# A change to a kernel

A Trainium2 kernel in Tile for eight cores. Each change is traced through the code before it is run; then its result is given, and at the end why.

## The inputs

From the reference program:

~~~python
D_MODEL = 1024
BATCH = 1
SEQ = 1024
DEPTH = 2
CHUNK = 64
N_META = 16
N_A_LAYERS = DEPTH // 2
N_B_LAYERS = DEPTH - N_A_LAYERS
GDN_HEADS = 8
GDN_HEAD_DIM = 128
GDN_WIDTH = GDN_HEADS * GDN_HEAD_DIM
CONV_WIDTH = 4
SB_HEADS = 16
SB_HEAD_DIM = 64
SB_WIDTH = SB_HEADS * SB_HEAD_DIM
SB_BLOCK = 128
D_FF = -(-(8 * D_MODEL) // (3 * 256)) * 256
GDN_IN_COLS = 4 * GDN_WIDTH + 2 * GDN_HEADS
EPS = 1e-6
kernel_name = "yoco_gdn_stickbreaking_hybrid"
_drawn_inputs = setup_float32
def setup_float32(seed: int = 0) -> dict:
    key = jax.random.key(0)
    ks = jax.random.split(key, 20)
    f32 = jnp.float32
    dense = lambda k, shape, fan_in: jax.random.normal(k, shape, f32) * (fan_in ** -0.5)
    gain = lambda k, shape: 1.0 + 0.02 * jax.random.normal(k, shape, f32)
    dt = jnp.exp(jax.random.uniform(ks[5], (N_A_LAYERS, GDN_HEADS), f32, math.log(1e-3), math.log(1e-1)))
    return {
        "x": jax.random.normal(ks[0], (BATCH, SEQ, D_MODEL), f32),
        "meta_tokens": jax.random.normal(ks[1], (N_META, D_MODEL), f32),
        "gdn_norm_g": gain(ks[2], (N_A_LAYERS, D_MODEL)),
        "gdn_w_in": dense(ks[3], (N_A_LAYERS, D_MODEL, GDN_IN_COLS), D_MODEL),
        "gdn_conv_w": dense(ks[4], (N_A_LAYERS, CONV_WIDTH, 3 * GDN_WIDTH), CONV_WIDTH),
        "gdn_a_log": jnp.log(jax.random.uniform(ks[6], (N_A_LAYERS, GDN_HEADS), f32, 1.0, 16.0)),
        "gdn_dt_bias": dt + jnp.log(-jnp.expm1(-dt)),
        "gdn_onorm_g": gain(ks[7], (N_A_LAYERS, GDN_HEAD_DIM)),
        "gdn_w_out": dense(ks[8], (N_A_LAYERS, GDN_WIDTH, D_MODEL), GDN_WIDTH),
        "kv_norm_g": gain(ks[9], (D_MODEL,)),
        "w_kv": dense(ks[10], (D_MODEL, 2 * SB_WIDTH), D_MODEL),
        "sb_norm_g": gain(ks[11], (N_B_LAYERS, D_MODEL)),
        "sb_w_q": dense(ks[12], (N_B_LAYERS, D_MODEL, SB_WIDTH), D_MODEL),
        "sb_w_o": dense(ks[13], (N_B_LAYERS, SB_WIDTH, D_MODEL), SB_WIDTH),
        "ffn_norm_g": gain(ks[14], (DEPTH, D_MODEL)),
        "ffn_w_gate_up": dense(ks[15], (DEPTH, D_MODEL, 2 * D_FF), D_MODEL),
        "ffn_w_down": dense(ks[16], (DEPTH, D_FF, D_MODEL), D_FF),
        "final_norm_g": gain(ks[17], (D_MODEL,)),
    }
def setup_float32(seed=0):
    import zlib
    import numpy as np
    out = dict(_drawn_inputs(seed))
    spreads = {}
    factors = {'gdn_onorm_g': 4.438,
     'kv_norm_g': 5.395,
     'sb_norm_g': 8.0,
     'ffn_norm_g': 3.021,
     'final_norm_g': 2.872}
    for name, (base, spread) in spreads.items():
        noise = np.random.default_rng([zlib.crc32(name.encode()), seed]).standard_normal(out[name].shape)
        drawn = base * np.exp(spread * noise) if base else spread * noise
        out[name] = __import__('jax').numpy.asarray(drawn.astype(out[name].dtype))
    for name, factor in factors.items():
        out[name] = (out[name] * factor).astype(out[name].dtype)
    return out
def setup_inputs():
    return {k: jnp.asarray(v).astype(jnp.bfloat16) for k, v in setup_float32(0).items()}
~~~

## The kernel

This version passes the check below. Parts that the changes do not touch are left out, as marked.

~~~python
from contextlib import ExitStack
import numpy as np
import concourse.bass as bass
import concourse.tile as tile
from concourse import mybir
from concourse.kernels.custom_comms.mesh import (
    tile_mesh_allgather_device,
    tile_mesh_alltoall_device,
)
FP = mybir.dt.float32
BF = mybir.dt.bfloat16
HF = mybir.dt.float16
AF = mybir.ActivationFunctionType
OP = mybir.AluOpType
D = 1024
L = 1152
NC_ = 9
EPS = 1e-6
DFF = 2816
GROUPS = [list(range(8))]
ASC = 1.0 / 16.0
NSLOT = 9
NSLOT2 = 7
DBG = 0
LNEXP = "natural_log_exp_and_others"
MANUAL = {mybir.EngineType.Activation}
def input_shard_spec():
    ax = ("core_a", "core_b", "hbm")
    return {"gdn_a_log": (None, ax), "gdn_dt_bias": (None, ax)}
# ... lines 30 to 47 left out
def kernel(tc, ins, outs):
    nc = tc.nc
    V, S, P, PE, SP = nc.vector, nc.scalar, nc.gpsimd, nc.tensor, nc.sync
# ... lines 51 to 56 left out
    with tc.sbuf_pool(name="per", bufs=1) as per, tc.sbuf_pool(name="ring", bufs=1) as ringp, ExitStack() as top:
        c16 = per.tile([128, 11, 128], HF, name="c16")
        c32 = per.tile([128, 3, 128], FP, name="c32")
# ... lines 60 to 70 left out
        epst = per.tile([128, 1], FP, name="epst")
        V.memset(epst[:], EPS)
        mhalf = per.tile([128, 6], FP, name="mhalf")
        V.memset(mhalf[:], -0.5)
        hA = per.tile([128, 8, 130], FP, name="hA")
        hB = per.tile([128, 8, 130], FP, name="hB")
        snd1 = per.tile([128, 8, 130], HF, name="snd1")
        rcv1 = per.tile([128, 8, 130], HF, name="rcv1")
        def dump(ap):
            with tc.sbuf_pool(name="dbg", bufs=1) as dp:
                t = dp.tile([128, 1024], BF, name="dbgt")
                V.tensor_copy(t[:].rearrange("p (a b) -> p a b", b=128) if len(ap.shape) == 3 else t[:], ap)
                SP.dma_start(out=out[0, 0:128, :], in_=t[:])
        def slot(pool, tag, nbuf, src_list, cols, nk, gate):
            t = pool.tile([128, 4096], BF, name=tag, tag=tag, bufs=nbuf)
            v = t[:, 0 : nk * cols].rearrange("p (k c) -> p k c", c=cols)
            if gate is not None:
                P.tensor_copy(v[0:1, 0, 0:1], gate)
            for dst, src in src_list:
                SP.dma_start(out=v[:, dst[0] : dst[1], dst[2] : dst[3]], in_=src)
            return v
        ring1 = (ringp, "wsl", NSLOT)
        def load_rows(ring, w, b0, nb, gate=None):
            slots = []
            for b in range(b0, b0 + nb, 4):
                n = min(4, b0 + nb - b)
                srcs = [((0, n, 0, 1024), w[b * 128 : (b + n) * 128, :].rearrange("(k p) c -> p k c", p=128))]
                slots.append(slot(*ring, srcs, 1024, 4, gate))
            return slots
        def load_cols(ring, w, c0, ncols, gate=None, step=512):
            r = []
            for c in range(c0, c0 + ncols, step):
                r.append(slot(*ring, [((0, 8, 0, step), w[:, c : c + step].rearrange("(k p) c -> p k c", p=128))], step, 8, gate))
            return r
        def load_gu(ring, w, j0, j1, gate=None):
            r = []
            for j in range(j0, j1):
                srcs = [
                    ((0, 8, 0, 256), w[:, j * 256 : (j + 1) * 256].rearrange("(k p) c -> p k c", p=128)),
                    ((0, 8, 256, 512), w[:, DFF + j * 256 : DFF + (j + 1) * 256].rearrange("(k p) c -> p k c", p=128)),
                ]
                r.append(slot(*ring, srcs, 512, 8, gate))
            return r
        with tc.sbuf_pool(name="gdn", bufs=1, side="right") as g, tc.psum_pool(name="gps", bufs=1) as pp, ExitStack() as st:
# ... lines 115 to 117 left out
            def psf(tag, nb):
                return pp.tile([128, 512], FP, name=tag, tag=tag, bufs=nb)
            def pj_():
                return psf("pj", 2)
            def iv_():
                return psf("iv", 4)
            def psh(dt=HF, tag="pj", nb=2):
                return pp.tile([128, 1024], dt, name=tag + "h", tag=tag, bufs=nb)
            wi = ins["gdn_w_in"]
            def wcols(c0, n, pid):
                return wi[0, :, bass.ds(pid * n + c0, n)].rearrange("(k p) c -> p k c", p=128)
            w_raw = g1.tile([128, 4, 8, 128], BF, name="w_raw")
            w_ab = g1.tile([128, 8, 2], BF, name="w_ab")
            xs = [g1.tile([128, 2, 1024], BF, name="xs%d" % i) for i in range(5)]
            vst = g1.tile([32, 128], BF, name="vst")
            vst2 = g1.tile([64, 128], BF, name="vst2")
            sc = g.tile([128, 2], BF, name="sc")
            onb = g1.tile([128, 128], BF, name="onb")
            xo = xs[4][:, 1, :]
            xm = g1.tile([16, 128], BF, name="xm")
# ... lines 138 to 141 left out
            for i in range(1, 5):
                n = 2 if i < 4 else 1
                t0 = (2 * i - 1) * 128
                SP.dma_start(out=xs[i][:, 0:n, :], in_=ins["x"][0, t0 : t0 + n * 128, :].rearrange("(t p) d -> p t d", p=128))
                if i == 2:
                    for u in range(2):
                        SP.dma_start(out=w_ab[:, :, u : u + 1], in_=wcols(4096 + 8 * u, 1, pid_s))
                if i == 1:
                    S.dma_start(out=c32[:], in_=c32_d[:, :].rearrange("p (a b) -> p a b", b=128))
            P.dma_start(out=vst[0:8, :], in_=ins["gdn_norm_g"][0, :].rearrange("(k p) -> k p", p=128))
            P.dma_start(
                out=vst[8:20, :],
                in_=ins["gdn_conv_w"][0].rearrange("i (a c) -> (i a) c", c=1024)[:, bass.ds(pid_p * 128, 128)],
            )
            P.dma_start(out=sc[:, 0:1], in_=ins["gdn_a_log"][0:1, 0:1].partition_broadcast(128))
            P.dma_start(out=sc[:, 1:2], in_=ins["gdn_dt_bias"][0:1, 0:1].partition_broadcast(128))
            for part in (1, 0, 2, 3):
                SP.dma_start(out=w_raw[:, part], in_=wcols(part * 1024, 128, pid_s))
            SP.dma_start(out=c16[:, 2:11, :], in_=c16_d[:, 256:1408].rearrange("p (a b) -> p a b", b=128))
            SP.dma_start(out=onb[:], in_=ins["gdn_onorm_g"][0:1, :].partition_broadcast(128))
            for n, (nm, row) in enumerate(
                [("ffn_norm_g", 0), ("ffn_norm_g", 1), ("kv_norm_g", None), ("sb_norm_g", 0), ("final_norm_g", None)]
            ):
                src = ins[nm][:] if row is None else ins[nm][row, :]
                SP.dma_start(out=vst2[n * 8 : (n + 1) * 8, :], in_=src.rearrange("(k p) -> k p", p=128))
            SP.dma_start(out=xo, in_=ins["x"][0, bass.ds(pid_s * 128, 128), :])
            SP.dma_start(out=xm[:], in_=ins["meta_tokens"][bass.ds(pid_s * 2, 2), :].rearrange("t (k p) -> (t k) p", p=128))
            ident_b = g1.tile([128, 128], BF, name="ident_b")
            V.tensor_copy(ident_b[:], ident)
            S.preload_act_table_set(LNEXP)
            xT = g1.tile([128, 8, L], BF, name="xT")
            ssq = g.tile([128, NC_], FP, name="ssq")
            rs = g.tile([128, NC_], FP, name="rs")
            rb = [g1.tile([128, 384], FP, name="rb%d" % i) for i in range(3)]
            ab = g.tile([128, NC_, 2], FP, name="ab")
            Wab = g1.tile([128, 8, 2], HF, name="Wab")
            W = w_raw.bitcast(HF) if hasattr(w_raw, "bitcast") else w_raw[:].bitcast(HF)
            diag = g1.tile([128, 12, 128], HF, name="diag")
            gv = g1.tile([128, 20], FP, name="gv")
            def scale_w(part):
                for k in range(8):
                    if part == 2:
                        S.mul(W[:, part, k, :], w_raw[:, part, k, :], gv[:, k : k + 1])
                    else:
                        V.tensor_scalar(W[:, part, k, :], w_raw[:, part, k, :], gv[:, k : k + 1], None, op0=OP.mult)
            def ab_mm(t):
                pa = iv_()
                for k in range(8):
                    PE.matmul(pa[:, 0:2], xT[:, k, t * 128 : (t + 1) * 128], Wab[:, k, :], start=k == 0, stop=k == 7)
                V.tensor_copy(ab[:, t, :], pa[:, 0:2])
            for ti, t in enumerate((1, 0, 2, 3, 4, 5, 6, 7, 8)):
# ... lines 193 to 198 left out
                junk = g1.tile([128, 1024], BF, name="junk", tag="junk", bufs=1)
                S.activation(junk[:], xt, AF.Square, accum_out=ssq[:, t : t + 1])
                if ti == 4:
                    pv = iv_()[:].bitcast(BF)
                    PE.transpose(pv[:, 0:20], vst[0:20, :], ident_b[0:20, 0:20])
                    V.tensor_copy(gv[:], pv[:, 0:20])
# ... lines 205 to 215 left out
                if t % 3 == 2:
                    S.activation(rs[:, t - 2 : t + 1], ssq[:, t - 2 : t + 1], AF.Ln, bias=epst[:], scale=1.0 / D)
                    S.activation(rs[:, t - 2 : t + 1], rs[:, t - 2 : t + 1], AF.Exp, scale=-0.5)
                    pr = iv_()
                    for q in range(3):
                        c = t - 2 + q
                        PE.matmul(pr[:, q * 128 : (q + 1) * 128], rs[:, c : c + 1].to_broadcast([128, 128]), ident32, start=True, stop=True)
                    V.tensor_copy(rb[t // 3][:], pr[:, 0:384])
            ab_mm(8)
            V.tensor_tensor(ab[:], ab[:], rs[:].unsqueeze(2).to_broadcast([128, NC_, 2]), op=OP.mult)
            scale_w(2)
            scf = g.tile([128, 2], FP, name="scf")
            P.tensor_copy(scf[:], sc[:])
            beta = g.tile([128, NC_], FP, name="beta")
            betah = g.tile([128, NC_], FP, name="betah")
            spt = g.tile([128, 2, NC_], FP, name="spt")
            spa = g.tile([128, 2, NC_], FP, name="spa")
            V.tensor_scalar(spt[:, 0, :], ab[:, :, 0], scf[:, 1:2], None, op0=OP.add)
            V.tensor_scalar(spt[:, 1, :], ab[:, :, 1], -1.0, None, op0=OP.mult)
            S.activation(spa[:], spt[:], AF.Abs)
            S.activation(spa[:], spa[:], AF.Exp, scale=-1.0)
            S.activation(spa[:], spa[:], AF.Ln, bias=1.0)
            V.scalar_tensor_tensor(spt[:], spt[:], 0.0, spa[:], op0=OP.max, op1=OP.add)
            gg = g.tile([128, NC_], FP, name="gg")
            S.activation(beta[:], spt[:, 1, :], AF.Exp, scale=-1.0)
            nexpa = g.tile([128, 1], FP, name="nexpa")
            S.activation(nexpa[:], scf[:, 0:1], AF.Exp)
            V.tensor_scalar(gg[:], spt[:, 0, :], nexpa[:], -1.0, op0=OP.mult, op1=OP.mult)
            P.tensor_scalar(betah[:], beta[:], 0.5, None, op0=OP.mult)
            pG = iv_()
            PE.matmul(pG[:, 0:9], triu32, gg[:], start=True, stop=True)
            PE.matmul(pG[:, 16:25], ones32, gg[:], start=True, stop=True)
            GG = g.tile([128, 2, NC_], FP, name="GG")
            nG = g.tile([128, NC_], FP, name="nG")
# ... lines 250 to 252 left out
            eG = g.tile([128, NC_], FP, name="eG")
            eglG = g.tile([128, NC_], FP, name="eglG")
            egl = g.tile([128, NC_], FP, name="egl")
            S.activation(eG[:], GG[:, 0, :], AF.Exp)
            S.activation(egl[:], GG[:, 1, :], AF.Exp)
            eG16 = g.tile([128, NC_], HF, name="eG16")
            P.tensor_copy(eG16[:], eG[:])
            V.tensor_tensor(eglG[:], GG[:, 1, :], GG[:, 0, :], op=OP.subtract)
            S.activation(eglG[:], eglG[:], AF.Exp)
            w_out = load_rows(ring1, ins["gdn_w_out"][0], 0, 8)
            gu1 = load_gu(ring1, ins["ffn_w_gate_up"][0], 0, 7)
            pj = [g1.tile([128, L], HF, name="pj%d" % i) for i in range(3)]
            for t in pj:
                P.memset(t[:, 0:112], 0.0)
            vec = per.tile([128, 48], FP, name="vec")
            def gains_T():
                pv = psh(BF)
                PE.transpose(pv[:, 0:40], vst2[0:40, :], ident_b[0:40, 0:40])
                S.copy(vec[:, 8:48], pv[:, 0:40])
                scale_w(3)
                yield
            PB = [g.tile([128, 7, 3, 128], HF, name="PB%d" % i) for i in range(2)]
            for t in PB:
                P.memset(t[:], 0.0)
            def gt(nm, gi, shape, dt=HF):
                return g.tile(shape, dt, name="%s_%d" % (nm, gi))
            def half(t, b, h):
                return t.rearrange("p c (n h b) -> p c n h b", h=2, b=b)[:, :, :, h, :]
            S32 = g.tile([128, 128], FP, name="S32")
            onh = g1.tile([128, 128], HF, name="onh")
            P.tensor_scalar(onh[:], onb[:], 0.5, None, op0=OP.mult)
            rsh = g.tile([128, NC_], FP, name="rsh")
            P.tensor_scalar(rsh[:], rs[:], 0.5, None, op0=OP.mult)
            idb = ident.unsqueeze(1).to_broadcast([128, 3, 128])
            ST = {}
            TS = [dict() for _ in range(3)]
            def decay(gi):
                c0 = 3 * gi
                psE = iv_()
                PE.matmul(psE[:, 0:384].rearrange("p (c i) -> p c i", i=128), ident, bigi.unsqueeze(1).to_broadcast([128, 3, 128]), start=True, stop=False)
                E = gt("E", gi, [128, 3, 128])
                for q in range(3):
                    PE.matmul(psE[:, q * 128 : (q + 1) * 128], gg[:, c0 + q : c0 + q + 1].to_broadcast([128, 128]), triu32, start=False, stop=q == 2)
                for q in range(3):
                    S.activation(E[:, q, :], psE[:, q * 128 : (q + 1) * 128], AF.Exp, bias=nG[:, c0 + q : c0 + q + 1])
                X = gt("X", gi, [128, 3, 128])
                Y = gt("Y", gi, [128, 3, 128])
                P.tensor_copy(X[:], idb)
                P.tensor_copy(Y[:], idb)
                TS[gi].update(E=E, X=X, Y=Y)
            def proj(gi):
                s0 = 112 if gi == 0 else 384 * gi
                s1 = 384 * (gi + 1)
                n = s1 - s0
                lo = s0 - 384 * gi
                qkv = [gt("qkv%d" % part, gi, [128, 384]) for part in range(3)]
                TS[gi]["qkv"] = qkv
                if lo:
                    for t in qkv:
                        P.memset(t[:, 0:lo], 0.0)
                def conv(part):
                    pc = pj_()
                    for i in range(4):
                        PE.matmul(pc[:, 0:n], diag[:, i * 3 + part, :], pj[part][:, s0 - 3 + i : s1 - 3 + i], start=i == 0, stop=i == 3)
                    th = g1.tile([128, 384], HF, name="th", tag="th", bufs=2)
                    S.activation(th[:, lo:384], pc[:, 0:n], AF.Tanh, scale=0.5)
                    V.scalar_tensor_tensor(qkv[part][:, lo:384], th[:, lo:384], 1.0, pc[:, 0:n], op0=OP.add, op1=OP.mult)
                    if part < 2:
                        sq = g1.tile([128, 384], BF, name="sq", tag="sq", bufs=2)
                        P.tensor_tensor(sq[:], qkv[part][:], qkv[part][:], op=OP.mult)
                        TS[gi]["sq%d" % part] = sq
                for part in (1, 0, 2):
                    ps = pj_()
                    for k in range(8):
                        PE.matmul(ps[:, 0:n], W[:, part, k, :], xT[:, k, s0:s1], start=k == 0, stop=k == 7)
                        if k == 3:
                            yield
                    V.tensor_tensor(pj[part][:, s0:s1], ps[:, 0:n], rb[gi][:, lo:384], op=OP.mult)
                    yield
                    if part != 1:
                        conv({0: 1, 2: 0}[part])
                        yield
                conv(2)
                yield
            def gate(gi):
                sg = gt("sg", gi, [128, 3, 128])
                TS[gi]["sg"] = sg
                for q in range(3):
                    t = 3 * gi + q
# ... lines 342 to 344 left out
                    th = g1.tile([128, 384], HF, name="th", tag="th", bufs=2)
                    S.activation(th[:, 0:128], pg[:, 0:128], AF.Tanh, scale=rsh[:, t : t + 1])
                    V.scalar_tensor_tensor(sg[:, q, :], th[:, 0:128], 1.0, pg[:, 0:128], op0=OP.add, op1=OP.mult)
                    P.tensor_tensor(sg[:, q, :], sg[:, q, :], onh[:], op=OP.mult)
                    yield
            def inv(gi):
                T = TS[gi]
                c0 = 3 * gi
                qhT, khT, vT = T["qkv"]
                E, X, Y = T["E"], T["X"], T["Y"]
                pnm = iv_()
                for part in (1, 0):
                    for q in range(3):
                        o = part * 3 + q
                        PE.matmul(pnm[:, o : o + 1], T["sq%d" % part][:, q * 128 : (q + 1) * 128], ones[:, 0:1], start=True, stop=True)
                rqk = gt("rqk", gi, [128, 6], FP)
                V.tensor_scalar(rqk[:], pnm[:, 0:6], 4 * EPS, None, op0=OP.add)
                P.tensor_tensor(rqk[:], rqk[:], mhalf[:], op=OP.pow)
                rk = rqk[:, 3:6]
                sm = gt("sm", gi, [128, 5, 3], FP)
                beG, eglGk, rq, rqs, rqr = [sm[:, i, :] for i in range(5)]
                b16 = gt("b16", gi, [128, 3])
                cs = slice(c0, c0 + 3)
                yield
                V.tensor_tensor(beG, beta[:, cs], rk, op=OP.mult)
                V.tensor_copy(b16[:], beG)
                V.tensor_tensor(beG, beG, eG[:, cs], op=OP.mult)
                V.tensor_tensor(eglGk, eglG[:, cs], rk, op=OP.mult)
                pb = iv_()
                for q in range(3):
                    PE.matmul(pb[:, q * 128 : (q + 1) * 128], b16[:, q : q + 1].to_broadcast([128, 128]), ident, start=True, stop=True)
                kbT = gt("kbT", gi, [128, 384])
                V.tensor_tensor(kbT[:], khT[:], pb[:, 0:384], op=OP.mult)
                P.tensor_tensor(E[:], E[:], rk.unsqueeze(2).to_broadcast([128, 3, 128]), op=OP.mult)
                P.tensor_scalar(rq, rqk[:, 0:3], 128.0**-0.5, None, op0=OP.mult)
                P.tensor_scalar(rqs, rq, 128.0**-0.5, None, op0=OP.mult)
                P.tensor_tensor(rqr, rq, rs[:, cs], op=OP.mult)
                T.update(rqs=rqs, rqr=rqr)
                yield
                pA = iv_()
                for q in range(3):
                    o = slice(q * 128, (q + 1) * 128)
                    PE.matmul(pA[:, o], khT[:, o], kbT[:, o], start=True, stop=True)
                AT = gt("AT", gi, [128, 3, 128])
                V.tensor_tensor(AT[:], pA[:, 0:384].rearrange("p (c i) -> p c i", i=128), E[:], op=OP.mult)
                yield
                def extra(l):
                    if l == 0:
                        pk = psh(HF, "iv", 4)
                        pk3 = pk[:].rearrange("p (c i) -> p c i", i=128)
                        for q in range(3):
                            o = slice(q * 128, (q + 1) * 128)
                            PE.transpose(pk3[:, q, :], khT[:, o], ident)
                            PE.transpose(pk3[:, 4 + q, :], vT[:, o], ident)
                        T["pk3"] = pk3
                        Kw = gt("Kw", gi, [128, 3, 128])
                        V.tensor_tensor(Kw[:], pk3[:, 0:3, :], beG.unsqueeze(2).to_broadcast([128, 3, 128]), op=OP.mult)
                        Kd = gt("Kd", gi, [128, 3, 128])
                        Vb = gt("Vb", gi, [128, 3, 128])
                        for q in range(3):
                            S.mul(Kd[:, q, :], pk3[:, q, :], eglGk[:, q : q + 1])
                        for q in range(3):
                            S.mul(Vb[:, q, :], pk3[:, 4 + q, :], betah[:, c0 + q : c0 + q + 1])
                        T.update(Kw=Kw, Kd=Kd, Vb=Vb)
                    if l == 2:
                        pq = iv_()
                        for q in range(3):
                            o = slice(q * 128, (q + 1) * 128)
                            PE.matmul(pq[:, o], khT[:, o], qhT[:, o], start=True, stop=True)
                        attnT = gt("attnT", gi, [128, 3, 128])
                        V.tensor_tensor(attnT[:], pq[:, 0:384].rearrange("p (c i) -> p c i", i=128), E[:], op=OP.mult)
                        T["attnT"] = attnT
                        psG = iv_()
                        for q in range(3):
                            PE.matmul(psG[:, q * 128 : (q + 1) * 128], eG16[:, c0 + q : c0 + q + 1].to_broadcast([128, 128]), ident, start=True, stop=True)
                        eGb = gt("eGb", gi, [128, 384])
                        S.copy(eGb[:], psG[:, 0:384])
                        qdT = gt("qdT", gi, [128, 384])
                        P.tensor_tensor(qdT[:], qhT[:], eGb[:], op=OP.mult)
                        T["qdT"] = qdT
                for l in range(7):
                    b = 1 << l
                    Pl = PB[gi % 2][:, l]
                    pP = iv_()
                    pv3 = pP[:, 0:192].rearrange("p (c n) -> p c n", n=64)
                    for q in range(3):
                        PE.matmul(pv3[:, q, :].rearrange("p (n b) -> p n b", b=b), AT[:, q, :], half(X[:], b, 0)[:, q], start=True, stop=True)
                    V.tensor_tensor(
                        half(Pl, b, 0),
                        pv3.rearrange("p c (n b) -> p c n b", b=b),
                        pmask[l].unsqueeze(1).to_broadcast([128, 3, 64]).rearrange("p c (n b) -> p c n b", b=b),
                        op=OP.mult,
                    )
                    yield
                    pY = iv_()
                    py3 = pY[:, 0:192].rearrange("p (c n b) -> p c n b", c=3, b=b)
                    if l < 6:
                        pX = iv_()
                        px3 = pX[:, 0:192].rearrange("p (c n b) -> p c n b", c=3, b=b)
                        PE.matmul(px3, ident, half(X[:], b, 0), start=True, stop=False)
                        for q in range(3):
                            PE.matmul(px3[:, q], Y[:, q, :], half(Pl, b, 0)[:, q], start=False, stop=q == 2)
                    PE.matmul(py3, ident, half(Y[:], b, 1), start=True, stop=False)
                    for q in range(3):
                        PE.matmul(py3[:, q], Pl[:, q, :], half(Y[:], b, 1)[:, q], start=False, stop=q == 2)
                    if l < 6:
                        S.copy(half(X[:], b, 0), px3)
                    V.tensor_copy(half(Y[:], b, 1), py3)
                    extra(l)
                    yield
                pw = iv_()
                for q in range(3):
                    PE.matmul(pw[:, q * 128 : (q + 1) * 128], T["Kw"][:, q, :], Y[:, q, :], start=True, stop=True)
                nwT = gt("nwT", gi, [128, 3, 128])
                S.mul(nwT[:], pw[:, 0:384].rearrange("p (c i) -> p c i", i=128), -1.0)
                T["nwT"] = nwT
                yield
            def finish(c, og, so):
                T, q = TS[c // 3], c % 3
                on = g.tile([128, 128], HF, name="on", tag="on", bufs=3)
                V.tensor_scalar(on[:], og[:], so[:], T["rqr"][:, q : q + 1], op0=OP.mult, op1=OP.mult)
                pt = psh()
                PE.transpose(pt[:, 0:128], on[:], ident)
                if c == 0:
                    S.copy(snd1[:, :, 128:130], pt[:, 112:128].rearrange("p (r t) -> p r t", t=2))
                else:
                    S.copy(snd1[:, c - 1, 0:128], pt[:, 0:128])
            def scan(gi):
                T = TS[gi]
                Y = T["Y"]
                for q in range(3):
                    c = 3 * gi + q
                    psa = psf("sa", 1)
                    pu = psa[:, 0:128]
                    pS = psa[:, 128:256]
                    po = psf("sb", 1)[:, 0:128]
                    S16 = ST.get("S16")
                    PE.matmul(pu, Y[:, q, :], T["Vb"][:, q, :], start=True, stop=c == 0)
                    if c > 0:
                        PE.matmul(pu, T["nwT"][:, q, :], S16[:], start=False, stop=True)
                    U = g.tile([128, 128], HF, name="U", tag="U", bufs=2)
                    V.tensor_copy(U[:], pu)
                    if c > 0:
                        PE.matmul(po, T["qdT"][:, q * 128 : (q + 1) * 128], S16[:], start=True, stop=False)
                    yield
                    if c < NC_ - 1:
                        PE.matmul(pS, T["Kd"][:, q, :], U[:], start=True, stop=True)
                        Sn = g.tile([128, 128], HF, name="S16", tag="S16", bufs=3)
                        if c == 0:
                            V.tensor_copy(Sn[:], pS)
                            V.tensor_copy(S32[:], pS)
                        else:
                            V.scalar_tensor_tensor(Sn[:], S32[:], egl[:, c : c + 1], pS, op0=OP.mult, op1=OP.add)
                            V.scalar_tensor_tensor(S32[:], S32[:], egl[:, c : c + 1], pS, op0=OP.mult, op1=OP.add)
                        ST["S16"] = Sn
                    PE.matmul(po, T["attnT"][:, q, :], U[:], start=c == 0, stop=True)
                    junk2 = g.tile([128, 128], BF, name="junk2", tag="junk2", bufs=2)
                    so = g.tile([128, 1], FP, name="so", tag="so", bufs=4)
                    S.activation(junk2[:], po, AF.Square, scale=T["rqs"][:, q : q + 1], accum_out=so[:])
                    og = g.tile([128, 128], FP, name="og", tag="og", bufs=2)
                    V.tensor_tensor(og[:], po, T["sg"][:, q, :], op=OP.mult)
                    V.tensor_scalar(so[:], so[:], EPS, None, op0=OP.add)
                    P.tensor_tensor(so[:], so[:], mhalf[:, 0:1], op=OP.pow)
                    yield
                    if "fin" in ST:
                        finish(*ST["fin"])
                    ST["fin"] = (c, og, so)
                yield
            def residual():
                ps = psh(BF)
                pst = ps[:].rearrange("p (k c) -> p k c", c=128)
                for k in range(8):
                    PE.transpose(pst[:, k, :], xo[:, k * 128 : (k + 1) * 128], ident_b[:])
                S.copy(hA[:, :, 0:128], pst)
                yield
                ps = psh(BF)
                PE.transpose(ps[:, 0:16], xm[:], ident_b[0:16, 0:16])
                S.copy(hA[:, :, 128:130], ps[:, 0:16].rearrange("p (t k) -> p k t", k=8))
                yield
            done = set()
            def seq(*items):
                for key, x in items:
                    yield from x
                    done.add(key)
            def drive(*streams):
                live = list(streams)
                while live:
                    for st_ in list(live):
                        need, gen = st_
                        if need <= done and next(gen, StopIteration) is StopIteration:
                            live.remove(st_)
            def decays(i):
                yield
                decay(i)
                yield
            decay(0)
            drive(
                (set(), seq(("p0", proj(0)), ("p1", proj(1)), ("p2", proj(2)), ("gt", gains_T()), ("g0", gate(0)), ("g1", gate(1)), ("g2", gate(2)), ("r", residual()))),
                ({"p0"}, decays(1)),
                ({"p1"}, decays(2)),
                ({"p0"}, seq(("i0", inv(0)))),
                ({"p1"}, seq(("i1", inv(1)))),
                ({"p2"}, seq(("i2", inv(2)))),
                ({"i0", "g0"}, seq(("s0", scan(0)))),
                ({"s0", "i1", "g1"}, seq(("s1", scan(1)))),
                ({"s1", "i2", "g2"}, seq(("s2", scan(2)))),
            )
            finish(*ST["fin"])
            mo.close()
            st.close()
            ring2p = top.enter_context(tc.sbuf_pool(name="ring2", bufs=1, reuse_waits="tile"))
            ring2 = (ring2p, "wsm", NSLOT2)
            gu1 += load_gu(ring2, ins["ffn_w_gate_up"][0], 7, 11)
            dn1 = load_rows(ring2, ins["ffn_w_down"][0], 0, 12)
        if DBG == 3:
            dump(snd1[:, :, 0:128])
            return
        tile_mesh_alltoall_device(tc, rcv1[:], snd1[:], replica_groups=GROUPS)
        dn1 += load_rows(ring1, ins["ffn_w_down"][0], 12, 10)
        wkv = load_cols(ring1, ins["w_kv"], 0, 2048)
        wq = load_cols(ring1, ins["sb_w_q"][0], 0, 1024)
        gu2 = load_gu(ring2, ins["ffn_w_gate_up"][1], 0, 4)
        MG = [(0, 3), (3, 6), (6, 8)]
        def gains(pool, h, n, specs):
            ts = [pool.tile([128, 8, 130], HF, name=nm) for nm, _ in specs]
            def cb(a, b):
                for t, (_, gi) in zip(ts, specs):
                    for m in range(a, b):
                        V.tensor_scalar(t[:, m, 0:n], h[:, m, 0:n], vec[:, gi * 8 + m : gi * 8 + m + 1], None, op0=OP.mult)
            return ts, cb
        def out_proj(pool, pp, ws, rhs, n, hin, hout, scale, nk, cb, nm):
            sq = pool.tile([128, 8, 130], BF, name="sqh" + nm)
            for a, b in MG:
                ps = pp.tile([128, 512], FP, name="ps", tag="ps", bufs=7)
                for m in range(a, b):
                    o = ps[:, (m - a) * n : (m - a + 1) * n]
                    for k in range(nk):
                        PE.matmul(o, ws[k // 4][:, k % 4, m * 128 : (m + 1) * 128], rhs[:, k, 0:n], start=k == 0, stop=k == nk - 1)
                src = ps[:, 0 : (b - a) * n].rearrange("p (m t) -> p m t", t=n)
                V.scalar_tensor_tensor(hout[:, a:b, 0:n], src, scale, hin[:, a:b, 0:n], op0=OP.mult, op1=OP.add)
                if cb is not None:
                    cb(a, b)
# ... lines 587 to 590 left out
        def rstd_of(pool, pp, sq, n, nm):
            ps = pp.tile([128, 512], FP, name="psr", tag="psr", bufs=1)
            for m in range(8):
                PE.matmul(ps[:, 0:n], ones, sq[:, m, 0:n], start=m == 0, stop=m == 7)
            r = pool.tile([128, 130], FP, name="rstd" + nm)
            S.activation(r[:, 0:n], ps[:, 0:n], AF.Ln, bias=epst[:], scale=1.0 / D)
            S.activation(r[:, 0:n], r[:, 0:n], AF.Exp, scale=-0.5)
            return r
        def ffn(pool, pp, hn, sq, h, hout, n, gu, dn, cb, nm):
            act = pool.tile([128, 22, 130], HF, name="act" + nm)
            r = None
            for j in range(11):
                pgt = pp.tile([128, 512], FP, name="ps", tag="ps", bufs=7)
                put = pp.tile([128, 512], FP, name="ps", tag="ps", bufs=7)
# ... lines 605 to 612 left out
                gr = pool.tile([128, 2, 130], FP, name="gr" + nm, tag="gr" + nm, bufs=3)
                V.tensor_tensor(gr[:, :, 0:n], pgt[:, 0 : 2 * n].rearrange("p (q t) -> p q t", t=n), rbc, op=OP.mult)
                sl = pool.tile([128, 2, 130], FP, name="sl" + nm, tag="sl" + nm, bufs=3)
# ... lines 616 to 627 left out
        snd2 = mid.tile([128, 8, 388], HF, name="snd2")
        rcv2 = mid.tile([128, 8, 388], HF, name="rcv2")
        snd3 = mid.tile([128, 8, 128], HF, name="snd3")
        rcv3 = mid.tile([128, 8, 128], HF, name="rcv3")
        with tc.sbuf_pool(name="la", bufs=1, side="right") as pool, tc.psum_pool(name="laps", bufs=1) as pp, tc.manual_schedule(engines={mybir.EngineType.Activation, mybir.EngineType.PE}):
            (hn1,), cb1 = gains(pool, hB, 130, [("hn1", 1)])
            sq1 = out_proj(pool, pp, w_out, rcv1, 130, hA, hB, 1.0, 8, cb1, "o1")
            (hk, hq), cb2 = gains(pool, hA, 130, [("hk", 3), ("hq", 4)])
            sq2 = ffn(pool, pp, hn1, sq1, hB, hA, 130, gu1, dn1, cb2, "f1")
            r = None
            for which, ws, src, n, c0 in ((0, wkv[0:2], hk, 130, 0), (1, wkv[2:4], hk, 130, 130), (2, wq, hq, 128, 260)):
                for a, b in MG:
                    ps = pp.tile([128, 512], FP, name="ps", tag="ps", bufs=7)
# ... lines 641 to 653 left out
                    rbc = r[:, 0:n].unsqueeze(1).to_broadcast([128, b - a, n])
                    V.scalar_tensor_tensor(snd2[:, a:b, c0 : c0 + n], sv, 0.125 if which == 2 else 1.0, rbc, op0=OP.mult, op1=OP.mult)
        if DBG == 4:
            dump(hA[:, :, 0:128])
            return
        tile_mesh_alltoall_device(tc, rcv2[:], snd2[:], replica_groups=GROUPS)
        gate2 = rcv2[0:1, 0, 0:1]
        wo = load_rows(ring1, ins["sb_w_o"][0], 0, 8, gate2)
        gu2 += load_gu(ring2, ins["ffn_w_gate_up"][1], 4, 7, gate2)
        gu2 += load_gu(ring1, ins["ffn_w_gate_up"][1], 7, 11, gate2)
        dn2 = load_rows(ring1, ins["ffn_w_down"][1], 0, 8, gate2)
        with tc.sbuf_pool(name="att", bufs=1, side="right") as ap_:
            Vt = ap_.tile([128, 9, 128], HF, name="Vt")
            km = ap_.tile([128, 16], HF, name="km")
            vm = ap_.tile([128, 16], HF, name="vm")
            V.tensor_copy(km[:].rearrange("p (s t) -> p s t", t=2), rcv2[:, :, 128:130])
            V.tensor_copy(vm[:].rearrange("p (s t) -> p s t", t=2), rcv2[:, :, 258:260])
            with tc.psum_pool(name="aps", bufs=1) as pp:
                pt = pp.tile([128, 8, 128], HF, name="pt", tag="pt", bufs=1)
                pt2 = pp.tile([128, 8, 128], HF, name="pt2", tag="pt2", bufs=1)
# ... lines 674 to 679 left out
            for gq in range(2):
                for b in list(range(4 * gq + 3, -1, -1)) + [8]:
                    q0 = max(b, 4 * gq) * 128 if b < 8 else gq * 512
                    blocks.append((gq, b, q0, (gq + 1) * 512 - q0))
            sps = {}
            cums = {}
            def zmm(ps, gq, b, q0, n, stop):
                np_ = 128 if b < 8 else 16
                for h in range(2):
                    kt = rcv2[h * 64 : (h + 1) * 64, b, 0:128] if b < 8 else km[h * 64 : (h + 1) * 64, :]
                    qs = rcv2[h * 64 : (h + 1) * 64, q0 // 128 : (q0 + n) // 128, 260:388]
                    PE.matmul(ps[0:np_, h, 0:n].rearrange("p (s t) -> p s t", t=128), kt, qs, start=True, stop=stop)
            with tc.psum_pool(name="zps", bufs=1) as pp:
                for gq, b, q0, n in blocks:
                    np_ = 128 if b < 8 else 16
                    ps = pp.tile([128, 2, 512], FP, name="z", tag="z", bufs=4)
                    zmm(ps, gq, b, q0, n, True)
                    sp = ap_.tile([128, 2, n], HF, name="sp%d_%d" % (gq, b))
                    S.activation(sp[0:np_], ps[0:np_, :, 0:n], AF.Softplus)
# ... lines 699 to 701 left out
                for gq in range(2):
                    prev = sps[gq, 4 * gq + 3]
                    pn = 128
                    for b in range(4 * gq + 2, -1, -1):
                        n = (gq + 1) * 512 - max(b, 4 * gq) * 128
                        cums[gq, b] = (prev, pn)
                        if n > pn:
                            cu = ap_.tile([128, 2, n], HF, name="cu%d_%d" % (gq, b))
                            V.tensor_copy(cu[:, :, 0 : n - pn], sps[gq, b][:, :, 0 : n - pn])
                            V.tensor_tensor(cu[:, :, n - pn : n], sps[gq, b][:, :, n - pn : n], prev[:], op=OP.add)
                        else:
                            cu = ap_.tile([128, 2, n], HF, name="cu%d_%d" % (gq, b))
                            V.tensor_tensor(cu[:], sps[gq, b][:], prev[:], op=OP.add)
                        prev, pn = cu, n
                    cums[gq, 8] = (prev, pn)
            with tc.psum_pool(name="lps", bufs=1) as pp:
                for gq in range(2):
                    po = pp.tile([128, 512], FP, name="po", tag="po", bufs=2)
                    bl = [x for x in blocks if x[0] == gq]
                    bl = [bl[-1]] + bl[:-1][::-1]
                    for bi, (_, b, q0, n) in enumerate(bl):
                        np_ = 128 if b < 8 else 16
                        ps = pp.tile([128, 2, 512], FP, name="Lg", tag="Lg", bufs=3)
                        zmm(ps, gq, b, q0, n, False)
                        diag_ = b < 8 and b >= 4 * gq
                        cum = cums.get((gq, b))
                        for h in range(2):
                            PE.matmul(ps[0:np_, h, 0:n], ntri[0:np_, 0:np_], sps[gq, b][0:np_, h, 0:n], start=False, stop=cum is None and not diag_)
                            if cum is not None:
                                ct, cn = cum
                                PE.matmul(ps[0:np_, h, n - cn : n], nones[:, 0:np_], ct[:, h, :], start=False, stop=not diag_)
                            if diag_:
                                PE.matmul(ps[0:np_, h, 0:128], ident, bigm, start=False, stop=True)
                        w = ap_.tile([128, 2, 512], HF, name="w", tag="w", bufs=2)
                        S.activation(w[0:np_, :, 0:n], ps[0:np_, :, 0:n], AF.Exp)
                        qo = q0 - gq * 512
                        for h in range(2):
                            PE.matmul(
                                po[h * 64 : (h + 1) * 64, qo : qo + n],
                                Vt[0:np_, b, h * 64 : (h + 1) * 64],
                                w[0:np_, h, 0:n],
                                start=bi == 0,
                                stop=bi == len(bl) - 1,
                            )
                    V.tensor_copy(snd3[:, 4 * gq : 4 * gq + 4, :].rearrange("p s t -> p (s t)"), po[:])
        if DBG == 5:
            dump(snd3[:])
            return
        tile_mesh_alltoall_device(tc, rcv3[:], snd3[:], replica_groups=GROUPS)
        dn2 += load_rows(ring1, ins["ffn_w_down"][1], 8, 14, rcv3[0:1, 0, 0:1])
        with tc.sbuf_pool(name="lb", bufs=1, side="right") as pool:
            mine = pool.tile([128, 8, 128], BF, name="mine")
            every = pool.tile([128, 8, 1024], BF, name="every")
            with tc.psum_pool(name="lbps", bufs=1) as pp, tc.manual_schedule(engines={mybir.EngineType.Activation, mybir.EngineType.PE}):
# ... lines 756 to 759 left out
                hf = pool.tile([128, 8, 128], HF, name="hf")
                pt = pp.tile([128, 8, 128], HF, name="ptf", tag="ps", bufs=7)
# ... lines 762 to 770 left out
~~~

## The check

Each version is built for the chip and then run in the instruction-level simulator with its race detector on. The run must end, and the outputs must be finite and agree with the reference within bounds. A version can fail by a data race, a semaphore race, a deadlock, NaN or inf, wrong values, a read of memory that it has not written, or a refusal by the build. The simulator fills memory that was never written with NaN and refuses most reads of bytes that still belong to an earlier tile. Tile gives a tile its slot at its first write; tiles of one tag take their slots in the order in which the code first writes them, while other ready work may be reordered; a deadlock over slots is found when the kernel is built.

## Change 1, to the kernel above

~~~diff
--- before.py
+++ after.py
@@ -449,7 +449,7 @@
                         PE.matmul(py3[:, q], Pl[:, q, :], half(Y[:], b, 1)[:, q], start=False, stop=q == 2)
                     if l < 6:
                         S.copy(half(X[:], b, 0), px3)
-                    V.tensor_copy(half(Y[:], b, 1), py3)
+                    S.copy(half(Y[:], b, 1), py3)
                     extra(l)
                     yield
                 pw = iv_()
@@ -458,11 +458,18 @@
                 nwT = gt("nwT", gi, [128, 3, 128])
                 S.mul(nwT[:], pw[:, 0:384].rearrange("p (c i) -> p c i", i=128), -1.0)
                 T["nwT"] = nwT
-                yield
+                pw = iv_()
+                for q in range(3):
+                    PE.matmul(pw[:, q * 128 : (q + 1) * 128], Y[:, q, :], T["Vb"][:, q, :], start=True, stop=True)
+                Ub = gt("Ub", gi, [128, 3, 128])
+                V.tensor_copy(Ub[:], pw[:, 0:384].rearrange("p (c i) -> p c i", i=128))
+                T["Ub"] = Ub
+                yield
+            sa = psf("sa", 1)
+            sb = psf("sb", 1)
             def finish(c, og, so):
-                T, q = TS[c // 3], c % 3
                 on = g.tile([128, 128], HF, name="on", tag="on", bufs=3)
-                V.tensor_scalar(on[:], og[:], so[:], T["rqr"][:, q : q + 1], op0=OP.mult, op1=OP.mult)
+                S.mul(on[:], og[:], so[:])
                 pt = psh()
                 PE.transpose(pt[:, 0:128], on[:], ident)
                 if c == 0:
@@ -471,24 +478,24 @@
                     S.copy(snd1[:, c - 1, 0:128], pt[:, 0:128])
             def scan(gi):
                 T = TS[gi]
-                Y = T["Y"]
                 for q in range(3):
                     c = 3 * gi + q
-                    psa = psf("sa", 1)
-                    pu = psa[:, 0:128]
-                    pS = psa[:, 128:256]
-                    po = psf("sb", 1)[:, 0:128]
+                    h = (c % 2) * 256
+                    pu = sa[:, h : h + 128]
+                    pS = sa[:, h + 128 : h + 256]
+                    po = sb[:, h : h + 128]
                     S16 = ST.get("S16")
-                    PE.matmul(pu, Y[:, q, :], T["Vb"][:, q, :], start=True, stop=c == 0)
                     if c > 0:
-                        PE.matmul(pu, T["nwT"][:, q, :], S16[:], start=False, stop=True)
-                    U = g.tile([128, 128], HF, name="U", tag="U", bufs=2)
-                    V.tensor_copy(U[:], pu)
-                    if c > 0:
+                        PE.matmul(pu, T["nwT"][:, q, :], S16[:], start=True, stop=True)
+                        U_ = g.tile([128, 128], HF, name="U", tag="U", bufs=2)
+                        V.tensor_tensor(U_[:], pu, T["Ub"][:, q, :], op=OP.add)
+                        U = U_[:]
                         PE.matmul(po, T["qdT"][:, q * 128 : (q + 1) * 128], S16[:], start=True, stop=False)
+                    else:
+                        U = T["Ub"][:, 0, :]
                     yield
                     if c < NC_ - 1:
-                        PE.matmul(pS, T["Kd"][:, q, :], U[:], start=True, stop=True)
+                        PE.matmul(pS, T["Kd"][:, q, :], U, start=True, stop=True)
                         Sn = g.tile([128, 128], HF, name="S16", tag="S16", bufs=3)
                         if c == 0:
                             V.tensor_copy(Sn[:], pS)
@@ -497,19 +504,19 @@
                             V.scalar_tensor_tensor(Sn[:], S32[:], egl[:, c : c + 1], pS, op0=OP.mult, op1=OP.add)
                             V.scalar_tensor_tensor(S32[:], S32[:], egl[:, c : c + 1], pS, op0=OP.mult, op1=OP.add)
                         ST["S16"] = Sn
-                    PE.matmul(po, T["attnT"][:, q, :], U[:], start=c == 0, stop=True)
+                    PE.matmul(po, T["attnT"][:, q, :], U, start=c == 0, stop=True)
                     junk2 = g.tile([128, 128], BF, name="junk2", tag="junk2", bufs=2)
                     so = g.tile([128, 1], FP, name="so", tag="so", bufs=4)
                     S.activation(junk2[:], po, AF.Square, scale=T["rqs"][:, q : q + 1], accum_out=so[:])
                     og = g.tile([128, 128], FP, name="og", tag="og", bufs=2)
                     V.tensor_tensor(og[:], po, T["sg"][:, q, :], op=OP.mult)
-                    V.tensor_scalar(so[:], so[:], EPS, None, op0=OP.add)
+                    P.tensor_scalar(so[:], so[:], EPS, None, op0=OP.add)
                     P.tensor_tensor(so[:], so[:], mhalf[:, 0:1], op=OP.pow)
-                    yield
+                    P.tensor_tensor(so[:], so[:], T["rqr"][:, q : q + 1], op=OP.mult)
                     if "fin" in ST:
                         finish(*ST["fin"])
                     ST["fin"] = (c, og, so)
-                yield
+                    yield
             def residual():
                 ps = psh(BF)
                 pst = ps[:].rearrange("p (k c) -> p k c", c=128)
@@ -555,11 +562,11 @@
             ring2p = top.enter_context(tc.sbuf_pool(name="ring2", bufs=1, reuse_waits="tile"))
             ring2 = (ring2p, "wsm", NSLOT2)
             gu1 += load_gu(ring2, ins["ffn_w_gate_up"][0], 7, 11)
-            dn1 = load_rows(ring2, ins["ffn_w_down"][0], 0, 12)
         if DBG == 3:
             dump(snd1[:, :, 0:128])
             return
         tile_mesh_alltoall_device(tc, rcv1[:], snd1[:], replica_groups=GROUPS)
+        dn1 = load_rows(ring2, ins["ffn_w_down"][0], 0, 12, rcv1[0:1, 0, 0:1])
         dn1 += load_rows(ring1, ins["ffn_w_down"][0], 12, 10)
         wkv = load_cols(ring1, ins["w_kv"], 0, 2048)
         wq = load_cols(ring1, ins["sb_w_q"][0], 0, 1024)
~~~

### Trace

1. The hunks in order.
 - `inv`: the `Y` half copy moves from `V` to `S`. It reads `py3` (PSUM, tag `iv`) and writes SBUF `Y`.
 - `inv` end: a second `iv_()` takes three matmuls `Y x Vb`. New tiles `Ub_0..2`, `[128, 3, 128]` HF, go in pool `g`.
 - `sa` and `sb` become one long-lived PSUM tile each, used in halves by the parity of `c`.
 - `finish`: `V.tensor_scalar` with two scalars becomes `S.mul(on[:], og[:], so[:])`.
 - `scan`: `pu` becomes one matmul, `U` is `pu + Ub`, and for c = 0 it is `Ub` itself.
 - `scan` end: EPS and the `rqr` factor go to `P`, and the yields move.
 - `dn1` row blocks 0 to 11 load after the all-to-all, gated by `rcv1`.

2. The `Y` copy. Does ScalarE accept the shapes? `half(Y[:], b, 1)` is `[128, 3, n, b]` and `py3` matches. At l = 0 that is n = 64, b = 1; at l = 3 it is n = 8, b = 8; at l = 6 it is n = 1, b = 64. The neighbour `S.copy(half(X[:], b, 0), px3)` has the same form. ScalarE reads PSUM and writes SBUF legally. The next reader of `Y`, a matmul, gets its dependency from the tile. Closed by the matching shapes and tracked tile.

3. `Ub` data. `Vb` is written in `extra(0)`, and the last half of `Y` at l = 6, both earlier than the new matmuls. The three outputs use columns 0:128, 128:256 and 256:384 of one bank, each with `start=True, stop=True`, so nothing accumulates across them. `T["Ub"]` is set before `inv` ends, and `scan(gi)` needs `"i%d"`. For c = 0, `U = T["Ub"][:, 0, :]`; for c = 4, `U` is `pu + Ub[:, 1, :]`; for c = 8, it uses index 2. Algebraically this is the former `Y·Vb + nwT·S16`, with one more fp16 rounding. The values hold.

4. The `sa`/`sb` banks. Tags are pj 2, iv 4, sa 1, sb 1: eight banks, the same total. c = 0 uses columns 0:256, c = 1 uses 256:512, c = 8 uses 0:256 again. In `sa` every matmul is a single `start=True, stop=True`, so cleared bits harm nothing. In `sb`, for c > 0, `po` opens with `qdT` (`start=True`) and closes with `attnT` (`start=False`). Could the opening of c + 1 clear the bits of c first? The `qdT` of c + 1 needs `Sn` of c, which needs `pS` of c. That does not itself order it after `attnT` of c, but both write one bank of one tile and Tile gives TensorE pairs in it queue order, with `attnT` of c traced first. The Trainium skill's PSUM page says a clear touches bits and leaves data, so the finished `po` of c survives. Readers on ScalarE and VectorE against a TensorE write to the other half are serialised within the tensor. No failure follows here.

5. `finish`. `so` is written by the activation's `accum_out`, then by `P` add, `P` pow and `P` mult with `rqr` (FP, `[128, 1]`). `S.mul` takes `so[:]` per partition as `S.mul(Kd..., eglGk[:, q : q + 1])` does. The product `og * so * rqr` is unchanged. `og` has two buffers: at c = 2 it needs og of c = 0, whose reader `finish(0)` was traced at c = 1. `on` has three, `so` four. Every release precedes the next acquisition in code, so no slot cycle appears. `ST["fin"]` at c = 8 is consumed by the last `finish` after `drive`.

6. `dn1`. `ring2` has seven slots: `gu1` takes 4 (j = 7..10), `dn1` takes 3 (blocks 0, 4, 8), total 7. The gate copies `rcv1[0:1, 0, 0:1]`, HF to BF, on GpSimd in SBUF; the DMA then overwrites that byte range in order. `ring2p` is held by `top`, so it is still open. Closed by 4 + 3 = 7.

7. Space while `per`, `ring`, the `g1` tiles and `g` are all live. New bytes are 3 × 768 = 2304 per partition. With tiles rounded to 32 bytes:
 - ring: 9 × 8192 = 73728.
 - per: 2816 + 1536 + 32 + 32 + 4160 + 4160 + 2080 + 2080 + 192 = 17088.
 - g1: `w_raw` 8192, `w_ab` and `Wab` 64, `xs` 20480, `vst`, `vst2`, `onb`, `xm`, `ident_b`, `onh` 1536, `xT` 18432, `rb` 4608, `diag` 3072, `gv` 96, `junk` 2048, `pj` 6912, `th` and `sq` 3072: 68512.
 - g before: small tiles and `S32` 1664, `PB` 10752, three groups of 16 × 768 + 128 = 37248, and `on`, `U`, `S16`, `junk2`, `so`, `og` 3712: 53376.
 The sum is 73728 + 17088 + 68512 + 53376 = 212704. Left-out lines can only add to it.

8. The limit. The Trainium skill's SBUF page gives 224 KiB active less 16 KiB descriptor scratch, about 208 KiB, which is 212992 bytes. The former version fits with 288 bytes to spare. The new one is 212704 + 2304 = 215008, which is 2016 over. Does removing something pay for it? The diff drops no SBUF tile: `U` keeps its tag and two buffers, `psa` was PSUM. Does the rounding decide it? Padding among the small tiles amounts to a few hundred bytes, less than 2016. Could the real limit be looser? The attention phase gives a cross-check: 17088 + 73728 + 57344 (`ring2`) + 16512 (`snd2`, `rcv2`, `snd3`, `rcv3`) + about 46400 (`Vt`, `sp`, `cu`, `w`, `km`, `vm`) is about 211072, also just under 212992. Both phases sit against the same figure, which supports it as the bound.

9. Can `g1` and `g` share bytes? `g` is on the right side and `g1` stays open until `st.close()`, or `mo.close()`, after `drive`; `g` tiles are used throughout that time. The line that opens `g1` is left out. `xT`, `W` and `pj` are read while `g` tiles are live, so the pools coexist.

10. Weighing. The scan rewrite, the shared PSUM halves, the Pool chain and the gated load all close. The remaining fault is certain on every schedule if the 208 KiB figure holds: the build should find no room for the `Ub` tiles. The uncertainty is the exact bound, which the skill gives only approximately. The forecast is a refusal by the build for lack of SBUF space.

Verdict before the run: the build refuses it (chance of passing: 30 in 100).

### Result

The version was refused by the build.

~~~text
ValueError: Not enough space for pool "gdn1" with 66.90625 kb per partition, max_allocated=0 in MemoryType.SB. There was 64.78125 kb per partition left
Pool allocated at kernel.py:115
~~~

## Trying a fix

Steps 7 and 8 found it: 66.90625 kb is their 68512 bytes for `g1`, against 64.78125 kb left, so 2176 bytes are missing. `Ub_0..2` take 2304. `Vb` dies at the new matmuls, so its tile can hold their result.

~~~diff
--- before.py
+++ after.py
@@ -462,5 +462,5 @@
                 for q in range(3):
                     PE.matmul(pw[:, q * 128 : (q + 1) * 128], Y[:, q, :], T["Vb"][:, q, :], start=True, stop=True)
-                Ub = gt("Ub", gi, [128, 3, 128])
+                Ub = T["Vb"]
                 V.tensor_copy(Ub[:], pw[:, 0:384].rearrange("p (c i) -> p c i", i=128))
                 T["Ub"] = Ub
~~~

Without the three tiles, 64.78125 + 2.25 = 67.03125 kb are left for 66.90625 kb, 128 bytes to spare. The copy overwrites `Vb` only after the three matmuls that read it, since it reads their bank and Tile tracks the tile. Shape and dtype agree, and `scan` reads only `Ub`. The remaining risk is a fault the refusal hid: queue order of the `po` groups in `sb`, or the gated `dn1` loads. Chance of passing: 85 in 100.

The patched version passed the check.

The pass confirms that removing the 2304 bytes of `Ub_0..2` is enough, and that the rest of the change holds in the simulator; the patched version was not run on a chip. The patch cures the fault for the check and keeps every part of the change. It adds no ordering, since the copy already had to follow the three matmuls through `pw`, and they follow the writes of `Vb`. It gives up only the old contents of `Vb`, which nothing reads later.

## Why change 1 failed

The build must place every pool that is live at one time within SBUF, and it names the pool that it cannot place, which need not be the one that grew. Here `g` grows, because `gt` names each tile by group. The rule comes from the message, with the Trainium skill's SBUF page giving the approximate bound.

Before the change nothing but a small margin protected these lines: 68640 bytes were left for `gdn1`, 128 more than it needs.

On a chip. The build refuses this version, so no program exists and nothing reaches a chip.

The trace in hindsight. Steps 7 and 8 decided it.

Step 8 is false in two numbers: "fits with 288 bytes to spare" should be 128, and "2016 over" should be 2176. The difference of 160 bytes is space that the printed tiles do not show against the assumed 212992.

The result settles the open doubts of steps 8 to 10: the bound is close enough to 208 KiB to refuse 2304 more bytes, and `gdn1` does coexist with `g`, which step 9 inferred because the opening line is left out. The pass of the patched version shows no second fault behind the refusal.

To carry over. When a change adds per-group tiles to a pool in a kernel that nearly fills SBUF, multiply the tile by the number of groups and add up every pool live at the same time, because the build may name a different pool from the one that grew.
